# A change to a kernel

A Trainium2 kernel in raw Bass. Each change is traced through the code before it is run; then its result is given, and at the end why.

## The inputs

From the reference program:

~~~python
D_MODEL = 1024
BATCH = 1
SEQ = 256
DEPTH = 2
N_META = 16
HEAD_DIM = 64
A_Q_HEADS = D_MODEL // HEAD_DIM
A_KV_HEADS = A_Q_HEADS // 4
IDX_HEADS = 8
IDX_DIM = 64
B_HEADS = D_MODEL // HEAD_DIM
D_FF = 4 * D_MODEL
BLOCK = 128
TOPK_MAX = 256
ROPE_THETA = 10000.0
EPS = 1e-6
N_A = DEPTH // 2
N_B = DEPTH - N_A
A_Q_W = A_Q_HEADS * HEAD_DIM
A_KV_W = A_KV_HEADS * HEAD_DIM
IDX_Q_W = IDX_HEADS * IDX_DIM
A_SPLITS = (A_Q_W, A_Q_W + A_KV_W, A_Q_W + 2 * A_KV_W,
            A_Q_W + 2 * A_KV_W + IDX_Q_W, A_Q_W + 2 * A_KV_W + IDX_Q_W + IDX_DIM)
A_IN_W = A_SPLITS[-1] + IDX_HEADS
B_W = B_HEADS * HEAD_DIM
KV_IN_W = 2 * B_W + B_HEADS
N_MIXERS = 2
N_CONV_LAYERS = (DEPTH + N_MIXERS - 1) // N_MIXERS
N_ATTN_LAYERS = DEPTH // N_MIXERS
CONV_WIDTH = 3
ATT_HEADS = 8
ATT_HEAD_DIM = D_MODEL // (2 * ATT_HEADS)
Q_BLOCK = 128
PEER_HEADS = 8
PEER_KEYS = 128
PEER_N_EXPERTS = PEER_KEYS * PEER_KEYS
PEER_TOPK = 16
PEER_QK_DIM = 256
PEER_HALF = PEER_QK_DIM // 2
def setup_inputs(seed=0):
    out = dict(first_inputs(seed))
    for name, value in second_inputs(seed + 1).items():
        if name != "x":
            out[name + "_2"] = value
    return out
def setup_inputs(seed=0):
    import zlib
    import numpy as np
    out = dict(_drawn_inputs(seed))
    spreads = {}
    factors = {'a_q_gain': 8.0,
     'a_k_gain': 8.0,
     'kv_norm': 6.09,
     'kv_k_gain': 8.0,
     'b_q_gain': 8.0,
     'attn_subln_g_2': 23.29}
    for name, (base, spread) in spreads.items():
        noise = np.random.default_rng([zlib.crc32(name.encode()), seed]).standard_normal(out[name].shape)
        drawn = base * np.exp(spread * noise) if base else spread * noise
        out[name] = __import__('jax').numpy.asarray(drawn.astype(out[name].dtype))
    for name, factor in factors.items():
        out[name] = (out[name] * factor).astype(out[name].dtype)
    return out
~~~

## The kernel

This version passes the check below. Parts that the changes do not touch are left out, as marked.

~~~python
import math
from contextlib import ExitStack
import numpy as np
import concourse.bass as bass
from concourse import mybir
F32 = mybir.dt.float32
F32R = mybir.dt.float32r
U32 = mybir.dt.uint32
ALU = mybir.AluOpType
ACT = mybir.ActivationFunctionType
AX = mybir.AxisListType
P = 128
D = 1024
KC = D // P
SEQ = 256
N_META = 16
T = SEQ + N_META
FF = 4 * D
HD = 64
HEADS = 16
TILE_N = 512
CPT = TILE_N // P
EPS = 1e-6
LN_EPS = 1e-5
NEG = -1.0e30
GONE = -3.0e38
TOPK = 64
# ... lines 28 to 39 left out
assert sum(sum(a) for a in AFTER_HEAD) == EARLY and EARLY % RING == 0
ROWS = [(0, N_META), (N_META, P), (N_META + P, P)]
G_KI, G_QI, G_KV, G_Q = 0, 1, 2, 3
G_AOUT = 5
G_W1 = [7, 32]
G_W2 = [15, 40]
G_F, G_BK, G_BV, G_BQ, G_BOUT = 23, 24, 26, 28, 30
G_CONV, G_COUT = 48, 54
G_QKV, G_WO = 60, 66
G_PQ = [56, 68]
N_TILES = 72
VEC = {}
def _vec_layout():
    at = 0
# ... lines 54 to 59 left out
N_VEC = _vec_layout()
TAB = {}
def _tab_layout():
    at = 0
# ... lines 64 to 69 left out
def build(nc, xT_in, w_stream, ada_w, tab_in, vec_in, alibi_in, subkeys, experts, lam_in, subln_in, out):
    ctx = ExitStack()
    with ctx:
        def sb(name, shape, dt=F32):
            return ctx.enter_context(nc.sbuf_tensor(name, shape, dt))
        def sem(name):
            return ctx.enter_context(nc.semaphore(name))
        def twin(name, shape, at):
            return nc.alloc_sbuf_tensor_at(name, shape, F32R, offset=at)
        at = -(-nc.sbuf_base // 32) * 32
        wring = sb("wring", [P, 2, KC, TILE_N])
        wlo = twin("wlo", [P, 2, KC, TILE_N], at)
        xT = sb("xT", [P, KC, T])
        whi = sb("whi", [P, KC, TILE_N], F32R)
        at = -(-nc.sbuf_base // 32) * 32
        hT = sb("hT", [P, KC, T])
        hTl = twin("hTl", [P, KC, T], at)
        hTh = sb("hTh", [P, KC, T], F32R)
        tab = sb("tab", [P, N_TAB])
        vec = sb("vec", [P, N_VEC])
# ... lines 90 to 95 stand in the diff
        arena_at = -(-nc.sbuf_base // 32) * 32
        arena = sb("arena", [P, ARENA])
        banks = [ctx.enter_context(nc.psum_tensor(f"bank{i}", [P, TILE_N], F32)) for i in range(8)]
# ... lines 99 to 114 left out
        def arena_twin(name, shape, start):
            return twin(name, shape, arena_at + 4 * start)
# ... lines 117 to 121 left out
        sqT = first(KC, T)
# ... lines 123 to 131 left out
        kA = m(2, T)
        vA = m(3, 256)
# ... lines 134 to 143 stand in the diff
        sq_pair = m(2, 2, T)
        m = carve(ATT)
        att_oB = carve(ATT)(3, D)
        kvl = arena_twin("kvl", [P, KC, T], m.at[0])
        kvT = m(KC, T)
        m = carve(ATT + 3 * D)
# ... lines 150 to 155 stand in the diff
        att_sm = m(4, T)
        att_p = m(4, T)
# ... lines 158 to 162 left out
        kvh = arena_twin("kvh", [P, KC, T], m.at[0])
# ... lines 164 to 166 left out
        fz = m(4, T)
# ... lines 168 to 196 left out
        xnT = m(KC, SEQ)
        sq2T = m(KC, SEQ)
        gbT = m(KC, SEQ)
        gcT = m(KC, SEQ)
        zT = m(KC, SEQ + 2)
        zcl = arena_twin("zcl", [P, KC, SEQ], m.at[0])
        zcT = m(KC, SEQ)
        zch = arena_twin("zch", [P, KC, SEQ], 4 * KC * SEQ)
# ... lines 205 to 209 left out
        hf = carve(3 * KC * SEQ)(KC, SEQ)
# ... lines 211 to 235 left out
        def table(name):
            at, n = TAB[name]
            return tab[:, at:at + n]
        def vcol(name, i=0, n=1):
            at, _ = VEC[name]
            return vec[:, at + i:at + i + n]
# ... lines 242 to 248 stand in the diff
        hi_done, lo_done = sem("hi_done"), sem("lo_done")
        hn_hi, hn_split, kv_hi, kv_split = sem("hn_hi"), sem("hn_split"), sem("kv_hi"), sem("kv_split")
        ot_split, h1_hi, h1_split = sem("ot_split"), sem("h1_hi"), sem("h1_split")
        mod_hi, mod_split, zc_hi, zc_split = sem("mod_hi"), sem("mod_split"), sem("zc_hi"), sem("zc_split")
        lin_done = sem("lin_done")
        sq_ready, ss_ready, rt_ready, hn_ready = sem("sq_ready"), sem("ss_ready"), sem("rt_ready"), sem("hn_ready")
        res_done = sem("res_done")
        dve_seq, act_seq, pool_seq = sem("dve_seq"), sem("act_seq"), sem("pool_seq")
# ... lines 257 to 263 stand in the diff
        relu_done, h1_done = sem("relu_done"), sem("h1_done")
        fz_done, fln_done, c_ready = sem("fz_done"), sem("fln_done"), sem("c_ready")
        ada_landed = [sem(f"ada_landed{s}") for s in range(2)]
        silu_done, ada_summed, ada_red, ada_ready = sem("silu_done"), sem("ada_summed"), sem("ada_red"), sem("ada_ready")
        mod_ready, xa_ready = sem("mod_ready"), sem("xa_ready")
        conv_copied, conv_z, conv_ready = sem("conv_copied"), sem("conv_z"), sem("conv_ready")
        xn_ready, mean_done, xc_done, sq2_done, var_done, rt2_done, ln_done = (
            sem("xn_ready"), sem("mean_done"), sem("xc_done"), sem("sq2_done"), sem("var_done"), sem("rt2_done"),
            sem("ln_done"))
# ... lines 273 to 280 left out
        d_qk, d_v, d_s, d_smd, d_nm, d_exp, d_ad, d_ptd, d_ptc, d_pvd, d_oc, d_sqd, d_ssd, d_rtd, d_on = (
            sem("d_qk"), sem("d_v"), sem("d_s"), sem("d_smd"), sem("d_nm"), sem("d_exp"), sem("d_ad"), sem("d_ptd"),
# ... lines 283 to 285 left out
        out_done = sem("out_done")
        items_a = [(r, i) for r in range(3) for i in range(HEADS)]
        items_b = [(r, i) for r in (1, 2) for i in range(HEADS)]
        items_all = [(0, n, r, i) for n, (r, i) in enumerate(items_a)] + [(1, n, r, i) for n, (r, i) in enumerate(items_b)]
        items_d = [(r, h) for r in range(2) for h in range(A_HEADS)]
        def head_of(layer, i):
            return (i % 4) * 4 + i // 4 if layer == 0 else i
# ... lines 293 to 304 stand in the diff
                    sp.dma_start(wring[:, s], w_stream[2 * p + s]).then_inc(w_landed[s], 16)
            sp.wait_ge(ln_done, 4 * KC)
            sp.dma_start(out, x2).then_inc(out_done, 16)
# ... lines 308 to 313 stand in the diff
            def ada_chunk(b, p, s, load):
# ... lines 315 to 367 left out
        def _(pe):
            mm = nc.tensor.matmul
            def parts(hi, lo, n0, n1):
                return lambda kc: (hi[:, kc, n0:n1], lo[:, kc, n0:n1])
# ... lines 372 to 377 left out
            def chunk(g, c, dst, rhs, ready=None):
                pe.wait_ge(lo_done, CPT * g + c + 1)
                for kc in range(KC):
                    if ready:
                        ready(kc)
# ... lines 383 to 389 stand in the diff
                    last.then_inc(lin_done, inc)
            def after(sem_, n):
                return lambda kc: pe.wait_ge(sem_, n + kc + 1)
# ... lines 393 to 400 stand in the diff
                items = items_a if layer == 0 else items_b
                base = 0 if layer == 0 else len(items_a)
                tiles0 = 0 if layer == 0 else 3
                def scores(n):
                    r, i = items[n]
                    q0, nq = ROWS[r]
# ... lines 407 to 409 left out
                    bank = banks[2 + n % 4][0:nq, 0:w]
                    if layer == 0:
                        j, g = i // 4, slice(32 * (i % 4), 32 * (i % 4) + 32)
                        mm(bank, qA[g, 2 * j, q0:w], kA[g, 0, 0:w], start=True, stop=False)
                        mm(bank, qA[g, 2 * j + 1, q0:w], kA[g, 1, 0:w], start=False, stop=True).then_inc(s_done, 1)
# ... lines 415 to 423 stand in the diff
                    pe.wait_ge(exp_done, base + n + 1)
                    if n >= 2 or layer:
                        pe.wait_ge(pt_copied, base + n - 1)
                    for kt in range(r + 1):
                        k0, nk = ROWS[kt]
                        last = nc.tensor.transpose(banks[6 + n % 2][0:nk, kt * P:kt * P + nq],
                                                   att_p[0:nq, n % 4, k0:k0 + nk], ident[0:nq, 0:nq])
                    last.then_inc(pt_done, 1)
                def values(n):
                    r, i = items[n]
                    q0, nq = ROWS[r]
# ... lines 435 to 468 left out
            def mlp(layer, n0):
# ... lines 470 to 488 left out
                for j in range(2):
                    for kb in range(4):
# ... lines 491 to 493 left out
                        for c in range(CPT):
# ... lines 495 to 499 left out
                            for kc in range(KC):
                                last = mm3(banks[c][:, 0:n], wparts(g, kc, c * P, (c + 1) * P),
                                           parts(h1h, h1l, 0, n)(kb * KC + kc), kb == 0 and kc == 0,
                                           kb == 3 and kc == KC - 1)
                            last.then_inc(lin_done, 1)
            def ada_reduce(b):
                pe.wait_ge(ada_summed, b + 1)
# ... lines 507 to 513 stand in the diff
            chunk(G_KI, 1, banks[1][:, 0:T], h_all)
            for r in (1, 2):
                q0, nq = ROWS[r]
# ... lines 517 to 586 left out
            def normed_chunks(g0, n0, w, rhs):
# ... lines 588 to 594 left out
                chunk_sums(n0 + 7)
            pe.wait_ge(fz_done, 1)
            normed_chunks(G_BK, 0, T, kv_all)
# ... lines 598 to 612 stand in the diff
            ada_reduce(2)
            norm_sums(3, N_META)
# ... lines 615 to 626 stand in the diff
                def slot(t, k, r):
                    base = SLOTS * (2 * layer + t)
                    pe.wait_ge(diag_ready, k * RING + (base + r + 1))
                    for b in range(2):
                        last = mm(banks[2 * t + b][:, :], diag[:, r], g_ring[:, r, D + b * TILE_N:D + (b + 1) * TILE_N],
                                  start=False, stop=False)
                    last.then_inc(slot_used[r], 1)
                def edges(t, start):
                    for b in range(2):
                        last = mm(banks[2 * t + b][:, :], table("zeros"), hrow[:, t, b * TILE_N:(b + 1) * TILE_N], start=start, stop=not start)
# ... lines 637 to 710 left out
            for x in range(4):
                for c in range(CPT):
                    if x:
                        pe.wait_ge(d_qk, 4 * (x - 1) + c + 1)
# ... lines 715 to 723 stand in the diff
                r, h = items_d[n]
# ... lines 725 to 776 left out
        def _(act):
            af = nc.scalar.activation
            seq = [0]
            def link(ins):
                seq[0] += 1
                ins.then_inc(act_seq, 1)
                act.wait_ge(act_seq, seq[0])
            def split_hi(g, c, free=0, p=0):
                if c == 0:
                    act.wait_ge(w_landed[g % 2], p * 16 + 16 * (g // 2 + 1))
                if g:
                    act.wait_ge(lin_done, p * (2 * CPT) + (CPT * (g - 1) + max(c + 1, free)))
                nc.scalar.copy(whi[:, :, c * P:(c + 1) * P], wring[:, g % 2, :, c * P:(c + 1) * P]).then_inc(hi_done, 1)
            def split_his(g, free=0):
                for c in range(CPT):
                    split_hi(g, c, free)
            def hi_parts(dst, src, n0, n1, ready, done, at):
# ... lines 794 to 803 stand in the diff
            def copy_turned(layer):
                n = 0 if layer == 0 else 6
                for r in ((0, 1, 2) if layer == 0 else (1, 2)):
                    q0, nq = ROWS[r]
                    for b in range(2):
                        act.wait_ge(ot_done, n + 1)
                        src = banks[6 + b][:, :].rearrange("p (c q) -> p c q", c=4)[:, :, 0:nq]
# ... lines 811 to 825 left out
            def relus(layer, n):
# ... lines 827 to 831 left out
                def two(p, s, wait):
                    for c in range(CPT):
# ... lines 834 to 836 left out
                        af(relu_buf[:, c, 0:n], banks[c][:, 0:n], ACT.Relu).then_inc(relu_done, 1)
# ... lines 838 to 842 left out
                with act.Fori(1, 4) as p:
# ... lines 844 to 856 stand in the diff
            nc.scalar.mul(wiA, banks[2][:, 0:16], IDX_HEADS ** -0.5 * HD ** -0.5).then_inc(wi_ready, 1)
            split_hi(1, 2, CPT)
            split_hi(1, 3, CPT)
            split_his(2)
            def pair_squares(n, g, b):
                act.wait_ge(lin_done, CPT * g + b + 1)
# ... lines 863 to 896 left out
            pair_root(4, T, 1.0 / HD, 0)
# ... lines 898 to 907 stand in the diff
            act.wait_ge(lin_done, CPT * G_F + CPT)
            split_his(G_BK, CPT)
            link(af(fz[0:16, 1], banks[0][0:16, 0:T], ACT.Abs, bias=vcol("f_bias")[0:16]))
            af(fz[0:16, 0], banks[0][0:16, 0:T], ACT.Identity, bias=vcol("f_bias")[0:16]).then_inc(fz_done, 1)
            link(af(fz[0:16, 2], fz[0:16, 1], ACT.Exp, scale=-1.0))
            af(fz[0:16, 2], fz[0:16, 2], ACT.Ln, bias=ones[0:16, 0:1]).then_inc(fln_done, 1)
            def chunk_square(n, g, c, w):
# ... lines 915 to 917 left out
                af(sq_k[:, n % 2, 0:w], banks[c][:, 0:w], ACT.Square).then_inc(pair_sq, 1)
            def chunk_roots(g0, n0, w, scale, eps):
                for x in range(8):
                    chunk_square(n0 + x, g0 + x // CPT, x % CPT, w)
                    split_hi(g0 + x // CPT + 1, x % CPT)
                    if x >= 1:
                        pair_root(5 + n0 + x - 1, w, scale, eps)
# ... lines 925 to 946 stand in the diff
                def gelu(t, k, r):
                    act.wait_ge(dot_done, k * RING + (SLOTS * (2 * layer + t) + r + 1))
                    af(gel8[:, r:r + 1], act8[:, r:r + 1], ACT.Gelu).then_inc(gelu_done, 1)
                def gate_exp(t, h0, h1, nth):
                    act.wait_ge(ts_shift, 3 * layer + nth)
                    af(ts_[:, t, h0:h1], ts_[:, t, h0:h1], ACT.Exp).then_inc(ts_exp, 1)
# ... lines 953 to 984 left out
                for t in range(2):
# ... lines 986 to 991 left out
                    for b in range(2):
                        nc.scalar.copy(frow[:, b * TILE_N:(b + 1) * TILE_N], banks[2 * t + b][:, :]).then_inc(f_copied, 1)
            hi_parts(hTh, hT, 0, SEQ, mod_ready, mod_hi, 0)
            for c in range(16):
                act.wait_ge(lin_done, CPT * G_CONV + c + 1)
                dst = gbT[:, c] if c < 8 else gcT[:, c - 8]
# ... lines 998 to 1006 stand in the diff
            act.dma_start(skT, subkeys[0]).then_inc(sk_landed, 16)
            peer_layer(0)
            layer_norm(1)
            act.wait_ge(ln_done, 16)
            act.dma_start(lam4, lam_in).then_inc(lam_landed, 16)
            act.dma_start(subln, subln_in).then_inc(lam_landed, 16)
            hi_parts(hTh, hT, 0, SEQ, mod_ready, mod_hi, 16)
            act.wait_ge(lam_sum, 1)
            af(lexp, lsum, ACT.Exp).then_inc(lam_exp, 1)
            for c in range(16):
                act.wait_ge(lin_done, CPT * G_QKV + c + 1)
                dst = dq[:, c] if c < 8 else dk[:, c - 8]
# ... lines 1019 to 1028 stand in the diff
                if n < N:
                    r, h = items_d[n]
# ... lines 1031 to 1068 left out
        def _(dve):
            v = nc.vector
            seq = [0]
            def link(ins):
                seq[0] += 1
                ins.then_inc(dve_seq, 1)
                dve.wait_ge(dve_seq, seq[0])
            def mark(ins):
                seq[0] += 1
                ins.then_inc(dve_seq, 1)
            def settle():
                dve.wait_ge(dve_seq, seq[0])
            def split_lo(g, c, p=0):
                dve.wait_ge(hi_done, p * (2 * CPT) + (CPT * g + c + 1))
                cols = slice(c * P, (c + 1) * P)
                v.tensor_tensor(wlo[:, g % 2, :, cols], wring[:, g % 2, :, cols], whi[:, :, cols].bitcast(F32),
                                ALU.subtract).then_inc(lo_done, 1)
# ... lines 1086 to 1088 left out
            def lo_part(dst, src, hi, hi_sem, n, done):
                dve.wait_ge(hi_sem, n)
                v.tensor_tensor(dst, src, hi.bitcast(F32), ALU.subtract).then_inc(done, 1)
# ... lines 1092 to 1115 left out
            def residual(g0, n0, last_of_tile):
                for x in range(2):
                    for g in range(g0 + x * last_of_tile, g0 + (x + 1) * last_of_tile - 1):
                        split_los(g + 1)
                    for c in range(CPT):
                        g = g0 + x * last_of_tile + last_of_tile - 1
                        dve.wait_ge(lin_done, CPT * g + c + 1)
# ... lines 1123 to 1132 stand in the diff
                        w = q0 + nq
                        dve.wait_ge(s_done, base + n + 1)
# ... lines 1135 to 1137 left out
                        v.tensor_tensor_reduce(att_sm[0:nq, n % 4, 0:w], banks[2 + n % 4][0:nq, 0:w], bias, 1.0, -3.0e38,
                                               ALU.add, ALU.max, att_mx[0:nq, r, i:i + 1]).then_inc(sm_done, 1)
# ... lines 1140 to 1152 left out
                    if n >= 3:
# ... lines 1154 to 1156 left out
                        if i == HEADS - 1:
                            dve.wait_ge(pv_done, base + x + 1)
                            link(v.reciprocal(att_rs[0:nq, r], att_sum[0:nq, r]))
                            for b in range(2):
# ... lines 1161 to 1170 left out
                                ins = v.tensor_tensor(dst, src, inv, ALU.mult)
# ... lines 1172 to 1175 left out
            def squares(layer, n):
# ... lines 1177 to 1193 left out
                with dve.Fori(1, 4) as p:
                    two(p, 0, True)
# ... lines 1196 to 1202 stand in the diff
            rope(banks[0][:, 0:T], banks[1][:, 0:T], kiA[:, 0], kiA[:, 1], ki_roped)
            split_los(1)
            for j in range(2):
                dve.wait_ge(lin_done, CPT * G_QI + 2 * j + 2)
# ... lines 1207 to 1213 left out
            def ada_add(b):
                dve.wait_ge(ada_red, b + 1)
                link(v.tensor_tensor(adaM[:, b], banks[5][:, 0:24], vcol("ada_b", 24 * b, 24), ALU.add))
                v.tensor_scalar(adaM[:, b, 8:24], adaM[:, b, 8:24], 1.0, None, ALU.add).then_inc(ada_ready, 1)
# ... lines 1218 to 1228 left out
            for n in range(2 * IDX_HEADS):
# ... lines 1230 to 1233 left out
                    dve.wait_ge(logit_used, n)
                before = scoreA[:, r - 1, 0:w] if h else causal[:, T - w:T]
# ... lines 1236 to 1254 stand in the diff
                turned_lo(n, *ROWS[n // 2], n % 2)
            residual(G_AOUT, 0, 1)
            ada_add(0)
# ... lines 1258 to 1261 left out
            norm_scale(2, 0, [(kvT, kvh, kvl, "kv_norm", 0, kv_hi, kv_split, 0), (hT, hTh, hTl, "attn_norm", 8, hn_hi, hn_split, 16)])
            split_los(G_BK)
            dve.wait_ge(fz_done, 1)
# ... lines 1265 to 1271 stand in the diff
                    split_lo(g0 + x // CPT + 1, x % CPT)
                    dve.wait_ge(pair_rt, n + 1)
# ... lines 1274 to 1282 left out
            for n in range(4):
                turned_lo(6 + n, *ROWS[1 + n // 2], n % 2)
            residual(G_BOUT, N_META, 1)
            ada_add(2)
# ... lines 1287 to 1318 stand in the diff
                    dve.wait_ge(lin_done, CPT * g0 + k + 1)
                    v.scalar_tensor_tensor(xnT[:, k], banks[k % CPT][:, 0:SEQ], adaM[:, i, 16 + k:17 + k], xaT[:, k],
                                           ALU.mult, ALU.add).then_inc(xn_ready, 1)
# ... lines 1322 to 1356 left out
            def gate_shift(t, h0, h1):
                n = h1 - h0
                link(v.tensor_copy(gsum[:, 0:n], ts_[:, t, h0:h1, 0:1].rearrange("p h a -> p (h a)")))
                v.tensor_tensor(ts_[:, t, h0:h1], ts_[:, t, h0:h1], gsum[:, 0:n].unsqueeze(2).to_broadcast([P, n, PK]),
                                ALU.subtract).then_inc(ts_shift, 1)
            def gate_norm(layer, t, h0, h1, nth):
                n = h1 - h0
                dve.wait_ge(ts_exp, 3 * layer + nth)
                link(v.tensor_reduce(gsum[:, 0:n], ts_[:, t, h0:h1], AX.X, ALU.add))
                link(v.reciprocal(ginv[:, 0:n], gsum[:, 0:n]))
                link(v.tensor_tensor(gate[:, t, h0 * PK:h1 * PK].rearrange("p (h k) -> p h k", h=n), ts_[:, t, h0:h1],
# ... lines 1368 to 1374 stand in the diff
                                           act8[:, r:r + 1]).then_inc(dot_done, 1)
# ... lines 1376 to 1422 left out
                for t in range(2):
                    for k in range(KC):
                        dve.wait_ge(ft_done, 4 * layer + 2 * t + k // 4 + 1)
                        v.scalar_tensor_tensor(xnT[:, k, t * P:(t + 1) * P],
# ... lines 1427 to 1460 stand in the diff
            v.tensor_reduce(lsum, lprod, AX.X, ALU.add).then_inc(lam_sum, 1)
            link(v.tensor_scalar(sublns, subln, 1.0 - LAM_INIT, None, ALU.mult))
            dve.wait_ge(lam_exp, 1)
            link(v.tensor_tensor(lneg, lexp[:, 1:2], lexp[:, 0:1], ALU.subtract))
# ... lines 1465 to 1470 stand in the diff
                    r, h = items_d[n]
# ... lines 1472 to 1498 left out
            for r in range(2):
                dve.wait_ge(d_rtd, r + 1)
                link(v.reciprocal(d_ri[:, r], d_rt[:, r]))
                link(v.tensor_tensor(heads(d_o[:, r]), heads(d_o[:, r]),
                                     d_ri[:, r].unsqueeze(2).to_broadcast([P, A_HEADS, P]), ALU.mult))
                v.tensor_tensor(heads(d_o2[:, r]), heads(d_o[:, r]),
                                sublns.unsqueeze(1).to_broadcast([P, A_HEADS, P]), ALU.mult).then_inc(d_on, 1)
# ... lines 1506 to 1512 stand in the diff
    a = np.asarray(a).reshape(-1, KC, P)
# ... lines 1514 to 1518 left out
def _constants():
    tab = np.zeros((P, N_TAB), np.float32)
    def put(name, a):
        at, n = TAB[name]
        tab[:a.shape[0], at:at + n] = a
    part = np.arange(P)
# ... lines 1525 to 1539 left out
    alibi = np.stack([np.where(dist >= 0, -s * dist * np.float32(HD ** 0.5), NEG) for s in slopes], 1).astype(np.float32)
# ... lines 1541 to 1569 left out
    vec = np.zeros((P, N_VEC), f32)
    def put(name, a):
        at, n = VEC[name]
# ... lines 1573 to 1578 left out
    for name, src in (("gain_q", "a_q_gain"), ("gain_k", "a_k_gain")):
# ... lines 1580 to 1586 left out
    tab, alibi = _constants()
# ... lines 1588 to 1609 left out
~~~

## The check

Each version is built for the chip and then run in the instruction-level simulator with its race detector on. The run must end, and the outputs must be finite and agree with the reference within bounds. A version can fail by a data race, a semaphore race, a deadlock, NaN or inf, wrong values, a read of memory that it has not written, or a refusal by the build. The simulator fills memory that was never written with NaN and refuses most reads of bytes that still belong to an earlier tile.

## Change 1, to the kernel above

~~~diff
--- before.py
+++ after.py
@@ -90,6 +90,9 @@
         alibi = sb("alibi", [P, A_HEADS, SEQ])
         adaM = sb("adaM", [P, 4, 24])
         c_silu = sb("c_silu", [P, KC])
+        warm = sb("warm", [P, 1])
+        ident_r = sb("ident_r", [P, P], F32R)
+        negsel_r = sb("negsel_r", [P, 16], F32R)
         rt = sb("rt", [P, 2, T])
         rinv = sb("rinv", [P, 2, T])
         ARENA = 28 * 1024
@@ -134,10 +137,10 @@
         wiA = m(16)
         maskA = m(2, T)
         top8 = m(8)
+        scoreA = m(2, T)
         att_oA = carve(m.at[0])(3, D)
         qiA = m(4, T)
         kiA = m(2, T)
-        scoreA = m(2, T)
         reluA = m(2, T)
         rope_t = m(4, T)
         pairn = m(2, T)
@@ -150,6 +153,10 @@
         kB = m(8, T)
         qB = m(8, SEQ)
         cT = m(T)
+        cth = arena_twin("cth", [P, T], m.at[0])
+        m(T)
+        ctl = arena_twin("ctl", [P, T], m.at[0])
+        m(T)
         vB = m(3, D)
         att_o = [att_oA, att_oB]
         m = carve(m.at[0])
@@ -242,7 +249,7 @@
         ident, ones = table("ident"), table("ones")
         causal = table("causal")
         x2 = xT[:, :, N_META:T]
-        const_landed = sem("const_landed")
+        x_landed, const_landed, alibi_landed = sem("x_landed"), sem("const_landed"), sem("alibi_landed")
         lam_landed = sem("lam_landed")
         sk_landed = sem("sk_landed")
         w_landed = [sem(f"w_landed{s}") for s in range(2)]
@@ -257,7 +264,7 @@
         ki_roped, wi_ready, qi_roped, v_ready = sem("ki_roped"), sem("wi_ready"), sem("qi_roped"), sem("v_ready")
         pair_sq, pair_ss, pair_rt, pair_done = sem("pair_sq"), sem("pair_ss"), sem("pair_rt"), sem("pair_done")
         logit_done, logit_relu, logit_used = sem("logit_done"), sem("logit_relu"), sem("logit_used")
-        mask_ready = sem("mask_ready")
+        ident_ready = sem("ident_ready")
         s_done, sm_done, nmx_done, exp_done = sem("s_done"), sem("sm_done"), sem("nmx_done"), sem("exp_done")
         pt_done, pt_copied, pv_done = sem("pt_done"), sem("pt_copied"), sem("pv_done")
         o_copied, ot_done, ot_copied = sem("o_copied"), sem("ot_done"), sem("ot_copied")
@@ -293,12 +300,11 @@
         block = ctx.enter_context(nc.Block())
         @block.sync
         def _(sp):
-            sp.dma_start(xT[:, :, :], xT_in).then_inc(const_landed, 16)
+            sp.dma_start(xT[:, :, :], xT_in).then_inc(x_landed, 16)
+            sp.dma_start(vec[:, :], vec_in).then_inc(const_landed, 16)
             sp.dma_start(tab[:, :], tab_in).then_inc(const_landed, 16)
-            sp.dma_start(vec[:, :], vec_in).then_inc(const_landed, 16)
             for s in range(2):
                 sp.dma_start(wring[:, s], w_stream[s]).then_inc(w_landed[s], 16)
-            sp.dma_start(alibi[:, :, :], alibi_in).then_inc(const_landed, 16)
             with sp.Fori(1, N_TILES // 2) as p:
                 for s in range(2):
                     sp.wait_ge(lin_done, p * (2 * CPT) + (s - 1) * CPT)
@@ -308,6 +314,7 @@
             sp.wait_ge(out_done, 16)
         @block.gpsimd
         def _(pool):
+            pool.wait_ge(w_landed[1], 16)
             for s in range(2):
                 pool.dma_start(ada_ring[:, s], ada_w[s]).then_inc(ada_landed[s], 16)
             pool.wait_ge(silu_done, 1)
@@ -383,7 +390,7 @@
                     last = mm3(dst, wparts(g, kc, c * P, (c + 1) * P), rhs(kc), kc == 0, kc == KC - 1)
                 last.then_inc(lin_done, 1)
             def rows(g, c0, n, dst, lhs, inc):
-                pe.wait_ge(lo_done, CPT * g + CPT)
+                pe.wait_ge(lo_done, CPT * g + -(-(c0 + n) // P))
                 for kc in range(KC):
                     last = mm3(dst, lhs(kc), wparts(g, kc, c0, c0 + n), kc == 0, kc == KC - 1)
                 if inc:
@@ -393,8 +400,8 @@
             def norm_sums(i, n0):
                 if i:
                     pe.wait_ge(ada_ready, i)
-                pe.wait_ge(sq_ready, i + 1)
                 for kc in range(KC):
+                    pe.wait_ge(sq_ready, 8 * i + kc + 1)
                     last = mm(banks[4][:, 0:T - n0], ones[:, 0:P], sqT[:, kc, n0:T], start=kc == 0, stop=kc == KC - 1)
                 last.then_inc(ss_ready, 1)
             def attention(layer):
@@ -415,9 +422,11 @@
                     else:
                         g = slice(64 * (i % 2), 64 * (i % 2) + 64)
                         mm(bank, qB[g, i // 2, q0 - N_META:w - N_META], kB[g, i // 2, 0:w], start=True, stop=False)
-                        mm(bank, cT[0:16, q0:w], ident[0:16, i:i + 1].to_broadcast([16, w]), start=False, stop=False)
-                        mm(bank, table("negsel")[0:16, i:i + 1].to_broadcast([16, nq]), cT[0:16, 0:w], start=False,
-                           stop=True).then_inc(s_done, 1)
+                        for part in (cth, ctl):
+                            mm(bank, part[0:16, q0:w], ident_r[0:16, i:i + 1].to_broadcast([16, w]), start=False, stop=False)
+                            last = mm(bank, negsel_r[0:16, i:i + 1].to_broadcast([16, nq]), part[0:16, 0:w], start=False,
+                                      stop=part is ctl)
+                        last.then_inc(s_done, 1)
                 def turn(n):
                     r, i = items[n]
                     q0, nq = ROWS[r]
@@ -507,7 +516,7 @@
                 for n in range(24):
                     last = mm(banks[5][:, n:n + 1], ada_acc[:, n], ones[:, 0:1], start=True, stop=True)
                 last.then_inc(ada_red, 1)
-            pe.wait_ge(const_landed, 64)
+            pe.wait_ge(const_landed, 32)
             norm_sums(0, 0)
             h_all = parts(hTh, hTl, 0, T)
             chunk(G_KI, 0, banks[0][:, 0:T], h_all, after(hn_split, 0))
@@ -598,15 +607,19 @@
             pe.wait_ge(pair_done, 5 + 8)
             for x in range(2):
                 g = G_BV + x
-                for r, (q0, nq) in enumerate(ROWS):
-                    if x:
-                        pe.wait_ge(v_ready, 3 + r + 1)
-                    rows(g, 0, TILE_N, banks[r][0:nq, :], parts(kvh, kvl, q0, q0 + nq), (1, 1, 2)[r])
+                for half in range(2):
+                    c0 = half * TILE_N // 2
+                    for r, (q0, nq) in enumerate(ROWS):
+                        if x and half == 0:
+                            pe.wait_ge(v_ready, 3 + r + 1)
+                        rows(g, c0, TILE_N // 2, banks[r][0:nq, c0:c0 + TILE_N // 2], parts(kvh, kvl, q0, q0 + nq),
+                             ((0, 0, 2), (1, 0, 1))[half][r])
             pe.wait_ge(v_ready, 9)
             pe.wait_ge(hn_split, 24)
             normed_chunks(G_BQ, 8, SEQ, parts(hTh, hTl, N_META, T))
             pe.wait_ge(pair_done, 5 + 16)
             pe.wait_ge(c_ready, 1)
+            pe.wait_ge(ident_ready, 2)
             attention(1)
             pe.wait_ge(ot_split, 10)
             out_proj(G_BOUT, SEQ, parts(hTh, hTl, N_META, T), 16)
@@ -615,12 +628,14 @@
             mlp(1, N_META)
             ada_reduce(3)
             def layer_norm(i):
-                pe.wait_ge(xn_ready, (8, 24, 32, 48)[i])
+                if i == 0:
+                    pe.wait_ge(ada_ready, 4)
                 for kc in range(KC):
+                    pe.wait_ge(xn_ready, (0, 16, 24, 40)[i] + kc + 1)
                     last = mm(banks[4][:, 0:SEQ], table("ones_mean"), xnT[:, kc], start=kc == 0, stop=kc == KC - 1)
                 last.then_inc(mean_done, 1)
-                pe.wait_ge(sq2_done, i + 1)
                 for kc in range(KC):
+                    pe.wait_ge(sq2_done, 8 * i + kc + 1)
                     last = mm(banks[5][:, 0:SEQ], table("ones_mean"), sq2T[:, kc], start=kc == 0, stop=kc == KC - 1)
                 last.then_inc(var_done, 1)
             def peer_layer(layer):
@@ -715,9 +730,12 @@
                     chunk(G_QKV + x, c, banks[c][:, 0:SEQ], h2, after(mod_split, 16) if x == 0 and c == 0 else None)
             for x in range(2):
                 g = G_QKV + 4 + x
-                for t in range(2):
-                    pe.wait_ge(d_qk, 12 + 2 * x + t + 1)
-                    rows(g, 0, TILE_N, banks[2 * x + t][:, :], parts(hTh, hTl, t * P, (t + 1) * P), 2)
+                for half in range(2):
+                    c0 = half * TILE_N // 2
+                    for t in range(2):
+                        pe.wait_ge(d_qk, 12 + 2 * x + t + 1)
+                        rows(g, c0, TILE_N // 2, banks[2 * x + t][:, c0:c0 + TILE_N // 2], parts(hTh, hTl, t * P, (t + 1) * P),
+                             ((0, 2), (1, 1))[half][t])
             pe.wait_ge(d_qk, 16)
             pe.wait_ge(d_v, 4)
             def d_scores(n):
@@ -794,10 +812,18 @@
                 for kc in range(KC):
                     act.wait_ge(ready, at + kc + 1)
                     nc.scalar.copy(dst[:, kc, n0:n1], src[:, kc, n0:n1]).then_inc(done, 1)
+            def norm_squares(i, n0, chunks):
+                for kc in chunks:
+                    if i:
+                        act.wait_ge(res_done, 8 * (i - 1) + kc + 1)
+                    af(sqT[:, kc, n0:T], xT[:, kc, n0:T], ACT.Square).then_inc(sq_ready, 1)
+            def last_tile(g, i, n0):
+                norm_squares(i, n0, range(CPT))
+                for c in range(CPT):
+                    norm_squares(i, n0, [CPT + c])
+                    split_hi(g + 1, c)
             def norm_root(i, n0):
-                if i:
-                    act.wait_ge(res_done, 8 * i)
-                af(sqT[:, :, n0:T], xT[:, :, n0:T], ACT.Square).then_inc(sq_ready, 1)
+                af(warm[:, :], vcol("eps", 0), ACT.Sqrt)
                 act.wait_ge(ss_ready, i + 1)
                 af(rt[:, 0, 0:T - n0], banks[4][:, 0:T - n0], ACT.Sqrt, scale=1.0 / D,
                    bias=vcol("eps", 0)).then_inc(rt_ready, 1)
@@ -844,13 +870,17 @@
                     two(p, 0, True)
                     two(p, 1, True)
                 hidden_hi(0, 31)
-                for g in range(G_W2[layer], G_W2[layer] + 8):
+                for g in range(G_W2[layer], G_W2[layer] + 7):
                     split_his(g + 1)
-            act.wait_ge(const_landed, 64)
-            af(c_silu[:, :], vcol("c", 0, KC), ACT.Silu).then_inc(silu_done, 1)
+            act.wait_ge(x_landed, 16)
+            norm_squares(0, 0, range(KC))
+            act.wait_ge(const_landed, 32)
+            nc.scalar.copy(ident_r[:, :], ident).then_inc(ident_ready, 1)
+            nc.scalar.copy(negsel_r[:, :], table("negsel")).then_inc(ident_ready, 1)
             split_his(0)
             norm_root(0, 0)
             hi_parts(hTh, hT, 0, T, hn_ready, hn_hi, 0)
+            af(c_silu[:, :], vcol("c", 0, KC), ACT.Silu).then_inc(silu_done, 1)
             split_hi(1, 0)
             split_hi(1, 1)
             act.wait_ge(lin_done, CPT * G_KI + 4)
@@ -898,10 +928,11 @@
             attention(0)
             copy_turned(0)
             split_his(G_AOUT + 1)
-            split_his(G_AOUT + 2)
+            last_tile(G_AOUT + 1, 1, 0)
             norm_root(1, 0)
             hi_parts(hTh, hT, 0, T, hn_ready, hn_hi, 8)
             relus(0, T)
+            last_tile(G_W2[0] + 7, 2, 0)
             norm_root(2, 0)
             hi_parts(kvh, kvT, 0, T, hn_ready, kv_hi, 16)
             hi_parts(hTh, hT, 0, T, hn_ready, hn_hi, 24)
@@ -925,22 +956,29 @@
                 pair_root(5 + n0 + 7, w, scale, eps)
             chunk_roots(G_BK, 0, T, 1.0 / HD, 0)
             for x in range(2):
+                split_hi(G_BV + x + 1, 0, 2)
+                split_hi(G_BV + x + 1, 1, 2)
                 for r, (q0, nq) in enumerate(ROWS):
-                    act.wait_ge(lin_done, CPT * (G_BV + x) + (1, 2, 4)[r])
-                    if r == 2:
-                        split_his(G_BV + x + 1, CPT)
+                    act.wait_ge(lin_done, CPT * (G_BV + x) + (3, 4, 4)[r])
+                    if r == 1:
+                        split_hi(G_BV + x + 1, 2, CPT)
+                        split_hi(G_BV + x + 1, 3, CPT)
                     nc.scalar.copy(vB[0:nq, r, x * TILE_N:(x + 1) * TILE_N], banks[r][0:nq, :]).then_inc(v_ready, 1)
             chunk_roots(G_BQ, 8, SEQ, 1.0, 1)
             attention(1)
             copy_turned(1)
             split_his(G_BOUT + 1)
-            split_his(G_BOUT + 2)
+            last_tile(G_BOUT + 1, 3, N_META)
             norm_root(3, N_META)
             hi_parts(hTh, hT, N_META, T, hn_ready, hn_hi, 32)
             relus(1, SEQ)
+            split_his(G_W2[1] + 8)
+            act.dma_start(alibi[:, :, :], alibi_in).then_inc(alibi_landed, 16)
             def layer_norm(i):
-                act.wait_ge(xc_done, i + 1)
-                af(sq2T[:, :, :], xnT[:, :, :], ACT.Square).then_inc(sq2_done, 1)
+                for kc in range(KC):
+                    act.wait_ge(xc_done, 8 * i + kc + 1)
+                    af(sq2T[:, kc], xnT[:, kc], ACT.Square).then_inc(sq2_done, 1)
+                af(warm[:, :], vcol("eps", 0), ACT.Sqrt)
                 act.wait_ge(var_done, i + 1)
                 af(rt[:, 0, 0:SEQ], banks[5][:, 0:SEQ], ACT.Sqrt, bias=vcol("eps", 2)).then_inc(rt2_done, 1)
             def peer_layer(layer):
@@ -998,9 +1036,11 @@
                 nc.scalar.copy(dst, banks[c % CPT][:, 0:SEQ]).then_inc(conv_copied, 1)
                 split_hi(G_CONV + c // CPT + 1, c % CPT)
             split_his(G_CONV + 5)
-            split_his(G_CONV + 6)
-            act.wait_ge(conv_z, 8)
-            hi_parts(zch, zcT, 0, SEQ, conv_ready, zc_hi, 0)
+            for kc in range(KC):
+                if kc < CPT:
+                    split_hi(G_CONV + 6, kc)
+                act.wait_ge(conv_ready, kc + 1)
+                nc.scalar.copy(zch[:, kc], zcT[:, kc]).then_inc(zc_hi, 1)
             split_his(G_COUT + 1)
             split_his(G_COUT + 2)
             layer_norm(0)
@@ -1019,10 +1059,13 @@
                 nc.scalar.copy(dst, banks[c % CPT][:, 0:SEQ]).then_inc(d_qk, 1)
                 split_hi(G_QKV + c // CPT + 1, c % CPT)
             for x in range(2):
+                split_hi(G_QKV + 5 + x, 0, 2)
+                split_hi(G_QKV + 5 + x, 1, 2)
                 for t in range(2):
-                    act.wait_ge(lin_done, CPT * (G_QKV + 4 + x) + 2 * t + 2)
+                    act.wait_ge(lin_done, CPT * (G_QKV + 4 + x) + t + 3)
                     if t:
-                        split_his(G_QKV + 5 + x, CPT)
+                        split_hi(G_QKV + 5 + x, 2, CPT)
+                        split_hi(G_QKV + 5 + x, 3, CPT)
                     nc.scalar.copy(dv[:, t, x * TILE_N:(x + 1) * TILE_N], banks[2 * x + t][:, :]).then_inc(d_v, 1)
             N = len(items_d)
             for n in range(N + 2):
@@ -1123,10 +1166,20 @@
                         k = CPT * x + c
                         v.tensor_tensor(xT[:, k, n0:T], banks[c][:, 0:T - n0], xT[:, k, n0:T], ALU.add).then_inc(res_done, 1)
                         split_lo(g + 1, c)
+            def select_keys(r):
+                w = sum(ROWS[r])
+                s = scoreA[:, r - 1, 0:w]
+                for _ in range(TOPK // 8):
+                    link(v.max(top8, s))
+                    link(v.match_replace(s, top8, s, GONE))
+                link(v.tensor_scalar(maskA[:, r - 1, 0:w], s, GONE / 2, NEG, ALU.is_gt, ALU.mult))
+                link(v.tensor_tensor(maskA[:, r - 1, 0:w], maskA[:, r - 1, 0:w], causal[:, T - w:T], ALU.add))
             def attention(layer):
                 items = items_a if layer == 0 else items_b
                 base = 0 if layer == 0 else len(items_a)
                 for n in range(len(items) + 3):
+                    if layer == 0 and n == HEADS + 8:
+                        select_keys(2)
                     if n < len(items):
                         r, i = items[n]
                         q0, nq = ROWS[r]
@@ -1196,7 +1249,8 @@
                     two(p, 1, True)
                 hidden_lo(0, 30)
                 hidden_lo(0, 31)
-            dve.wait_ge(const_landed, 64)
+            dve.wait_ge(x_landed, 16)
+            dve.wait_ge(const_landed, 32)
             split_los(0)
             norm_scale(0, 0, [(hT, hTh, hTl, "attn_norm", 0, hn_hi, hn_split, 0)])
             dve.wait_ge(lin_done, CPT * G_KI + 2)
@@ -1236,19 +1290,13 @@
                 v.scalar_tensor_tensor(scoreA[:, r - 1, 0:w], reluA[:, n % 2, 0:w], wiA[:, 8 * (r - 1) + h:8 * (r - 1) + h + 1],
                                        before, ALU.mult, ALU.add).then_inc(logit_used, 1)
             dve.wait_ge(logit_used, 2 * IDX_HEADS)
-            for r in (1, 2):
-                w = sum(ROWS[r])
-                s = scoreA[:, r - 1, 0:w]
-                for _ in range(TOPK // 8):
-                    link(v.max(top8, s))
-                    link(v.match_replace(s, top8, s, GONE))
-                link(v.tensor_scalar(maskA[:, r - 1, 0:w], s, GONE / 2, NEG, ALU.is_gt, ALU.mult))
-                link(v.tensor_tensor(maskA[:, r - 1, 0:w], maskA[:, r - 1, 0:w], causal[:, T - w:T], ALU.add))
             for n in range(1, 5):
                 pair_norm(n, 2 * ((n - 1) % 2), "gain_q", qA[:, 2 * n - 2], qA[:, 2 * n - 1])
                 if n < 3:
                     split_lo(4, 2 * n - 2)
                     split_lo(4, 2 * n - 1)
+                if n == 2:
+                    select_keys(1)
             split_los(5)
             attention(0)
             for n in range(6):
@@ -1265,7 +1313,9 @@
             link(v.tensor_scalar(fz[0:16, 3], fz[0:16, 0], 0.0, None, ALU.min))
             dve.wait_ge(fln_done, 1)
             link(v.tensor_tensor(fz[0:16, 3], fz[0:16, 3], fz[0:16, 2], ALU.subtract))
-            v.tensor_tensor_scan(cT[0:16], ones[0:16, 0:T], fz[0:16, 3], 0.0, ALU.mult, ALU.add).then_inc(c_ready, 1)
+            link(v.tensor_tensor_scan(cT[0:16], ones[0:16, 0:T], fz[0:16, 3], 0.0, ALU.mult, ALU.add))
+            link(v.tensor_copy(cth[0:16], cT[0:16]))
+            v.tensor_tensor(ctl[0:16], cT[0:16], cth[0:16].bitcast(F32), ALU.subtract).then_inc(c_ready, 1)
             def chunk_norms(g0, n0, w, gain, dst):
                 for x in range(8):
                     n = 5 + n0 + x
@@ -1287,32 +1337,36 @@
             norm_scale(3, N_META, [(hT, hTh, hTl, "mlp_norm", 8, hn_hi, hn_split, 24)])
             squares(1, SEQ)
             residual(G_W2[1], N_META, 4)
-            ada_add(3)
-            dve.wait_ge(ada_ready, 4)
-            dve.wait_ge(res_done, 32)
-            def modulate(i, dst):
-                for c in range(KC + 2):
-                    if c < KC:
-                        v.tensor_scalar(dst[:, c, 0:SEQ], x2[:, c], adaM[:, i, 8 + c:9 + c], adaM[:, i, c:c + 1], ALU.mult,
-                                        ALU.add).then_inc(mod_ready, 1)
-                    if c >= 2:
-                        k = c - 2
-                        lo_part(hTl[:, k, 0:SEQ], dst[:, k, 0:SEQ], hTh[:, k, 0:SEQ], mod_hi, 8 * i + k + 1, mod_split)
-            def layer_norm(i):
+            dve.wait_ge(ada_ready, 3)
+            def modulate_chunk(i, dst, c):
+                v.tensor_scalar(dst[:, c, 0:SEQ], x2[:, c], adaM[:, i, 8 + c:9 + c], adaM[:, i, c:c + 1], ALU.mult,
+                                ALU.add).then_inc(mod_ready, 1)
+            def modulate_lo(i, dst, c):
+                lo_part(hTl[:, c, 0:SEQ], dst[:, c, 0:SEQ], hTh[:, c, 0:SEQ], mod_hi, 8 * i + c + 1, mod_split)
+            def layer_norm(i, dst=None):
                 dve.wait_ge(xn_ready, (8, 24, 32, 48)[i])
                 dve.wait_ge(mean_done, i + 1)
-                mean = banks[4][:, 0:SEQ].unsqueeze(1).to_broadcast([P, KC, SEQ])
-                v.tensor_tensor(xnT, xnT, mean, ALU.subtract).then_inc(xc_done, 1)
+                for c in range(KC):
+                    v.tensor_tensor(xnT[:, c], xnT[:, c], banks[4][:, 0:SEQ], ALU.subtract).then_inc(xc_done, 1)
                 dve.wait_ge(rt2_done, i + 1)
                 link(v.reciprocal(rinv[:, 0, 0:SEQ], rt[:, 0, 0:SEQ]))
-                dve.wait_ge(xc_done, i + 1)
-                for c in range(KC):
-                    mark(v.scalar_tensor_tensor(xnT[:, c], xnT[:, c], vcol("ln_g", 8 * i + c), rinv[:, 0, 0:SEQ], ALU.mult,
-                                                ALU.mult))
-                settle()
-                for c in range(KC):
-                    v.tensor_scalar(x2[:, c], xnT[:, c], vcol("ln_b", 8 * i + c), None, ALU.add).then_inc(ln_done, 1)
-                dve.wait_ge(ln_done, 8 * i + 8)
+                dve.wait_ge(xc_done, 8 * i + 8)
+                scaled = []
+                for n in range(KC + 4):
+                    if n < KC:
+                        mark(v.scalar_tensor_tensor(xnT[:, n], xnT[:, n], vcol("ln_g", 8 * i + n), rinv[:, 0, 0:SEQ], ALU.mult,
+                                                    ALU.mult))
+                        scaled.append(seq[0])
+                    if 1 <= n < KC + 1:
+                        c = n - 1
+                        dve.wait_ge(dve_seq, scaled[c])
+                        v.tensor_scalar(x2[:, c], xnT[:, c], vcol("ln_b", 8 * i + c), None, ALU.add).then_inc(ln_done, 1)
+                    if 2 <= n < KC + 2:
+                        dve.wait_ge(ln_done, 8 * i + n - 1)
+                        if dst is not None:
+                            modulate_chunk(i + 1, dst, n - 2)
+                    if n >= 4 and dst is not None:
+                        modulate_lo(i + 1, dst, n - 4)
             def mixer_residual(i, g0, n_before):
                 link(v.tensor_scalar(xaT, x2, ALPHA, None, ALU.mult))
                 for k in range(KC):
@@ -1368,7 +1422,6 @@
                                      ginv[:, 0:n].unsqueeze(2).to_broadcast([P, n, PK]), ALU.mult))
             def peer_layer(layer):
                 i = 2 * layer + 1
-                modulate(i, hf)
                 def dot(t, k, r):
                     dve.wait_ge(g_landed[r], k * 16 + (16 * (SLOTS // RING * (2 * layer + t)) + 16))
                     v.tensor_tensor_reduce(g_ring[:, r, 0:D], g_ring[:, r, 0:D], hrow[:, t], 1.0, 0.0, ALU.mult, ALU.add,
@@ -1427,34 +1480,47 @@
                                                banks[4 + 2 * t + k // 4][:, (k % 4) * P:(k % 4 + 1) * P],
                                                adaM[:, i, 16 + k:17 + k], xa2[:, k, t * P:(t + 1) * P], ALU.mult,
                                                ALU.add).then_inc(xn_ready, 1)
-            modulate(0, hT)
+            for n in range(KC + 2):
+                if n < KC:
+                    dve.wait_ge(res_done, 24 + n + 1)
+                    modulate_chunk(0, hT, n)
+                if n >= 2:
+                    modulate_lo(0, hT, n - 2)
+            ada_add(3)
+            dve.wait_ge(ada_ready, 4)
             link(v.memset(zT[:, :, 0:2], 0.0))
             for g in range(G_CONV + 1, G_CONV + 5):
                 split_los(g)
-            for c in range(KC):
-                dve.wait_ge(lin_done, CPT * G_CONV + 16 + c + 1)
-                dve.wait_ge(conv_copied, 16)
-                v.tensor_tensor(zT[:, c, 2:SEQ + 2], banks[c % CPT][:, 0:SEQ], gcT[:, c], ALU.mult).then_inc(conv_z, 1)
-                split_lo(G_CONV + 5 + c // CPT, c % CPT)
-            dve.wait_ge(conv_z, 8)
-            for c in range(KC):
-                mark(v.tensor_scalar(zcT[:, c], zT[:, c, 0:SEQ], vcol("conv_w", c), None, ALU.mult))
-            for tap in (1, 2):
-                settle()
-                for c in range(KC):
-                    mark(v.scalar_tensor_tensor(zcT[:, c], zT[:, c, tap:tap + SEQ], vcol("conv_w", 8 * tap + c), zcT[:, c],
-                                                ALU.mult, ALU.add))
-            settle()
-            for c in range(KC + 2):
-                if c < KC:
+            dve.wait_ge(conv_copied, 16)
+            tap_done = {}
+            for n in range(KC + 6):
+                if n < KC:
+                    dve.wait_ge(lin_done, CPT * G_CONV + 16 + n + 1)
+                    v.tensor_tensor(zT[:, n, 2:SEQ + 2], banks[n % CPT][:, 0:SEQ], gcT[:, n], ALU.mult).then_inc(conv_z, 1)
+                    split_lo(G_CONV + 5 + n // CPT, n % CPT)
+                for tap in range(3):
+                    c = n - 1 - tap
+                    if not 0 <= c < KC:
+                        continue
+                    src, w = zT[:, c, tap:tap + SEQ], vcol("conv_w", 8 * tap + c)
+                    if tap == 0:
+                        dve.wait_ge(conv_z, c + 1)
+                        mark(v.tensor_scalar(zcT[:, c], src, w, None, ALU.mult))
+                    else:
+                        dve.wait_ge(dve_seq, tap_done[c])
+                        mark(v.scalar_tensor_tensor(zcT[:, c], src, w, zcT[:, c], ALU.mult, ALU.add))
+                    tap_done[c] = seq[0]
+                c = n - 4
+                if 0 <= c < KC:
+                    dve.wait_ge(dve_seq, tap_done[c])
                     v.tensor_tensor(zcT[:, c], zcT[:, c], gbT[:, c], ALU.mult).then_inc(conv_ready, 1)
-                if c >= 2:
-                    lo_part(zcl[:, c - 2], zcT[:, c - 2], zch[:, c - 2], zc_hi, c - 1, zc_split)
+                c = n - 6
+                if 0 <= c < KC:
+                    lo_part(zcl[:, c], zcT[:, c], zch[:, c], zc_hi, c + 1, zc_split)
             mixer_residual(0, G_COUT, 0)
-            layer_norm(0)
+            layer_norm(0, hf)
             peer_layer(0)
-            layer_norm(1)
-            modulate(2, hT)
+            layer_norm(1, hT)
             dve.wait_ge(lam_landed, 32)
             link(v.tensor_tensor(lprod, lam4.rearrange("p (a b) d -> p a b d", b=2)[:, :, 0],
                                  lam4.rearrange("p (a b) d -> p a b d", b=2)[:, :, 1], ALU.mult))
@@ -1465,6 +1531,7 @@
             link(v.tensor_scalar(lneg, lneg, -LAM_INIT, None, ALU.add))
             for g in range(G_QKV + 1, G_WO + 1):
                 split_los(g)
+            dve.wait_ge(alibi_landed, 16)
             N = len(items_d)
             for n in range(N + 2):
                 if n < N:
@@ -1506,7 +1573,7 @@
             for n in range(4):
                 turned_lo(10 + n, n // 2 * P, P, n % 2)
             mixer_residual(2, G_WO, 0)
-            layer_norm(2)
+            layer_norm(2, hf)
             peer_layer(1)
             layer_norm(3)
 def _chunked(a):
~~~

### Trace

1. Hunks in order.
- Buffers: `warm`, `ident_r` and `negsel_r` are added. `scoreA` moves ahead of the `att_oA` overlay. `cth` and `ctl` each take T more arena columns.
- Semaphores: `x_landed`, `alibi_landed` and `ident_ready` are added and `mask_ready` goes. `const_landed` now counts 32.
- SP/Pool: `vec` loads before `tab`, alibi leaves SP, and Pool waits on `w_landed[1]`.
- PE: `rows` waits on part of a tile. `norm_sums` and `layer_norm` wait per chunk. Layer-1 scores use `cth`/`ctl`. Value projections run in column halves.
- ACT: squares go per chunk (`norm_squares`, `last_tile`), Silu moves later, the copies and splits around the values change, alibi is loaded here, and the `zch` loop loses its `conv_z` wait.
- DVE: `select_keys` splits into two calls. `modulate` becomes `modulate_chunk`/`modulate_lo`. `layer_norm(i, dst)` interleaves scale, bias, modulate and lo parts. `ada_add(3)` moves later, and the conv taps are pipelined.

2. Are the constants landed before use? Two DMAs increment `const_landed`, so 32 needs both full counts. `xT` has its own `x_landed`, awaited by ACT and DVE. The alibi DMA on ACT is matched by `dve.wait_ge(alibi_landed, 16)` before the differential items. Pool's wait for 16 is met by the first load of slot 1. These close.

3. `select_keys(2)` runs at n = HEADS + 8 = 24. Row-2 items start at n = 32, so the mask is written first on the same queue with `link` waits. `scoreA` now sits before `carve(m.at[0])`, so the `att_oA` overlay does not cover it. `select_keys(1)` precedes `attention(0)`, whose row-1 items start at 16.

4. Column halves in `G_BV`: increments by (half, r) are 0, 0, 2, 1, 0, 1. ACT waits for 3 before reading bank 0 and 4 for banks 1 and 2. Bank 0 is complete at 3. Does the second half's start flag damage the first half? The Trainium skill's PSUM page says the flag clears bits and not data, and the first half's group has already finished. `split_hi(..., 0, 2)` needs lin_done +2, at which point both lower 128-column chunks have been used by all three rows. The `G_QKV` version increments 0, 2, 1, 1, and ACT waits for t + 3: 3 for bank 2x, 4 for 2x+1. Both match.

5. `last_tile(G_AOUT + 1, 1, 0)`: squares 0..3 wait on res_done 1..4, which come from x = 0. Then square 4 + c precedes `split_hi(g + 1, c)`, and DVE adds the residual for c before waiting on that split. There is no cycle. The MLP case has `relus` stopping at tile +7 and `last_tile` or `split_his(G_W2[1] + 8)` supplying +8. Whether `sqT` overlaps the hidden buffers lies in omitted lines, so nothing is concluded.

6. Layer-1 scores: `c_ready` follows the writes of `cth` (linked) and `ctl`. PE waits `ident_ready` 2, given by two ACT copies. Of `cth` and `ctl` only partitions 0..15 are written and read. Both operands of each new product are F32R.

7. `ada_add(3)` reads bank 5 after the first modulation. Chunk i = 0 reads `adaM[:, 0]`, covered by `ada_ready` 3. PE next writes bank 5 in `layer_norm(0)`, which now waits `ada_ready` 4.

8. Conv pipeline: at n = 4 DVE does `split_lo(G_CONV + 6, 0)`, which needs ACT's kc = 0 split. That split needs tile 53 chunk 0, already consumed by DVE's own lin_done wait in that trip. DVE then raises conv_ready 1, ACT copies `zch[:, 0]`, and n = 6 waits zc_hi 1. At n = 5 the split (54, 1) follows ACT's conv_ready 1, already given. The last zc_hi wait, 8 at n = 13, follows conv_ready 8 at n = 11. There is no cycle. Any `zch` overlap with `gcT` depends on partly omitted carve lines.

9. `layer_norm(0, hf)` at n = 4 calls `modulate_lo(1, hf, 0)`, waiting for mod_hi 9. On ACT, after `layer_norm(0)`, only a DMA issue without a wait stands before `peer_layer(0)`, whose opening lines are omitted. No printed line blocks it.

10. `layer_norm(1, hT)` needs the same test: which ACT instruction supplies mod_hi 17? `modulate_lo(2, hT, 0)` passes `8 * i + c + 1` = 17. The third group comes from `hi_parts(hTh, hT, 0, SEQ, mod_ready, mod_hi, 16)` on ACT, after 8 increments for each of i = 0 and i = 1.

11. Before that call ACT runs, unchanged: `layer_norm(1)`, `act.wait_ge(ln_done, 16)`, two DMA starts, then `hi_parts`. How far has DVE taken `ln_done` by then? Layer norm 0 left 8. In the loop for i = 1:
- n = 0 scales chunk 0.
- n = 1 does the bias of chunk 0, ln_done 9.
- n = 2 reaches 10, waits ln_done 9, modulates chunk 0.
- n = 3 reaches 11, modulates chunk 1.
- n = 4 reaches 12, modulates chunk 2, then waits mod_hi 17.

12. ACT holds at ln_done 16, which needs chunk 7's bias at DVE n = 8. DVE holds at n = 4 for mod_hi 17, which needs ACT past that wait. Both queues are in order, so neither can get round its wait, and no other printed instruction raises `ln_done`. In the old code all eight bias adds came in `layer_norm(1)` before `modulate(2, hT)`, so 16 was reached first.

13. Does another path release it? ACT's `layer_norm(1)` finishes: xc_done reaches 16 before this loop, and PE's var_done needs only the squares. That brings ACT to the `ln_done` wait and no further. The lam loads sit behind the same wait.

14. Weighing: the wait cycle between `act.wait_ge(ln_done, 16)` and `modulate_lo(2, hT, 0)` is certain on every schedule. The earlier places traced close on printed lines or depend on omitted lines. The forecast is a hang after the first peer layer, with DVE stopped at mod_hi 17 and ACT at ln_done 16.

Verdict before the run: it deadlocks (chance of passing: 3 in 100).

### Result

The version deadlocked.

~~~text
DeadlockException: Deadlock detected!
simulate(): machine quiescent with 52 timeline(s) still parked — deadlock:
  core 0 I-12249: parked on SemWait { wait: SyncWait { sync_type: semaphore, id: 173, ant_name: Some("ln_done"), wait_mode: sem_ge_imm, wait_value: Some(16), wait_reg: None }, receive_overhead_ns: 4 }
  core 0 I-16490: parked on SemWait { wait: SyncWait { sync_type: semaphore, id: 116, ant_name: Some("mod_hi"), wait_mode: sem_ge_imm, wait_value: Some(17), wait_reg: None }, receive_overhead_ns: 7 }
  core 0 I-18311: parked on SemWait { wait: SyncWait { sync_type: semaphore, id: 120, ant_name: Some("lin_done"), wait_mode: sem_ge_reg, wait_value: None, wait_reg: Some("SP_tmp_74") }, receive_overhead_ns: 0 }
[cut]
~~~

## Trying a fix

Steps 10 to 12 found this. `ln_done` 16 is the wait of I-12249, matching ACT's `act.wait_ge(ln_done, 16)`, and `mod_hi` 17 is that of I-16490, matching DVE's first `modulate_lo(2, hT, 0)`. ACT must make the hi parts before it waits to load `lam4` and `subln`.

~~~diff
--- before.py
+++ after.py
@@ -1048,8 +1048,8 @@
             peer_layer(0)
             layer_norm(1)
+            hi_parts(hTh, hT, 0, SEQ, mod_ready, mod_hi, 16)
             act.wait_ge(ln_done, 16)
             act.dma_start(lam4, lam_in).then_inc(lam_landed, 16)
             act.dma_start(subln, subln_in).then_inc(lam_landed, 16)
-            hi_parts(hTh, hT, 0, SEQ, mod_ready, mod_hi, 16)
             act.wait_ge(lam_sum, 1)
             af(lexp, lsum, ACT.Exp).then_inc(lam_exp, 1)
~~~

ACT now answers `mod_ready` 17 to 24 with `mod_hi` 17 to 24, so the DVE loop runs through and `ln_done` reaches 16 at n = 8. The two loads keep their wait and still precede the `lam_sum` wait, so `lam_landed` 32 is reached. No count or space changes. The risk is a second fault in the differential attention or second peer layer, which this run never reached; their printed waits close, which leaves the left-out lines. Chance of passing: 86 in 100.

The patched version passed the check.

The pass confirms that the cycle is gone and that the second peer layer and differential attention show the checker no hidden fault; the patched version was not run on a chip. It cures the fault. The two loads now follow all eight hi copies, giving up an earlier issue. "ACT must make the hi parts" first is too strong: VectorE could instead hold its `modulate_lo` calls until the eighth bias add.

## Why change 1 failed

The deciding rule comes from the code: a wait on another engine may stand between an engine's increments only if the answer needs none of the increments behind that wait. In the passing kernel `layer_norm(1)` issued all eight bias adds before `modulate(2, hT)`, which protected the ScalarE wait. The Trainium skill's TensorE page calls these two queues strict FIFO, so a chip would hang as well (not run).

The trace in hindsight. The forecast was right, and by the real cause. Steps 10 to 12 decided it, and they hold. Step 9 rested on left-out opening lines of `peer_layer(0)`; the failing run settles it, because VectorE got past `mod_hi` 9 and stopped at 17. The doubts about overlaps of `sqT` in step 5 and `zch` in step 8 hung on left-out layout; the patched version's pass shows that the checker found no fault there.

To carry over. When a loop is interleaved so that a wait on another engine falls between its increments, take each wait that engine meets before it answers and check that its value can be reached without any increment that stands behind the new wait. Here an unchanged `ln_done` 16 met a loop that had brought the count only to 12.
